# A change to a kernel

A Trainium2 kernel in raw Bass. Each change is traced through the code before it is run; then its result is given, and at the end why.

## The inputs

From the reference program:

~~~python
D_MODEL = 1024
BATCH = 1
SEQ = 256
DEPTH = 2
N_BRANCH = 4
A_HEADS = 4
A_HEAD_DIM = 128
A_WIDTH = A_HEADS * A_HEAD_DIM
IDX_HEADS = 4
IDX_DIM = 64
TOPK_MAX = 256
CB_WIDTH = 512
CB_CONV = 31
CC_WIDTH = 512
CC_CONV = 3
SB_HEADS = 4
SB_HEAD_DIM = 128
SB_WIDTH = SB_HEADS * SB_HEAD_DIM
D_FF = 2816
FFN_CONV = 3
ROPE_THETA = 500000.0
ROT_FRACTION_DIV = 4
BLOCK_Q = 128
NORM_EPS = 1e-6
SPLIT_SIZES = (A_WIDTH, A_WIDTH, A_WIDTH, IDX_HEADS * IDX_DIM, IDX_DIM, IDX_HEADS,
               2 * CB_WIDTH, 3 * CC_WIDTH, 3 * SB_WIDTH, N_BRANCH * D_MODEL)
N_IN = sum(SPLIT_SIZES)
RMS_EPS = 1e-6
Q_BLOCK = 128
MLA_HEADS = 4
MLA_NOPE = 64
MLA_ROPE = 32
MLA_V = 64
MLA_Q_LORA = 256
MLA_KV_LORA = 128
MLA_WIDTH = MLA_HEADS * MLA_V
ROPE_THETA_2 = 10000.0
GDN_HEADS = 4
GDN_DK = 128
GDN_DV = 128
GDN_CONV = 4
GDN_CHUNK = 64
GDN_WIDTH = GDN_HEADS * GDN_DV
MOBA_HEADS = 4
MOBA_DH = 64
MOBA_BLOCK = 256
MOBA_TOPK = 3
MOBA_WIDTH = MOBA_HEADS * MOBA_DH
T5_BUCKETS = 32
def setup_inputs(seed=0):
    out = dict(first_inputs(seed))
    for name, value in second_inputs(seed + 1).items():
        if name != "x":
            out[name + "_2"] = value
    return out
def setup_inputs(seed=0):
    import zlib
    import numpy as np
    out = dict(_drawn_inputs(seed))
    spreads = {}
    factors = {'g_qa': 6.894,
     'g_ka': 6.419,
     'cb_ln_b': 5.441,
     'norm_w_2': 8.0,
     'mla_q_norm_2': 8.0,
     'mla_w_uq_2': 2.901,
     'mla_kv_norm_2': 8.0,
     'gdn_norm_w_2': 8.0,
     't5_table_2': 4.911,
     'final_norm_w_2': 2.782}
    for name, (base, spread) in spreads.items():
        noise = np.random.default_rng([zlib.crc32(name.encode()), seed]).standard_normal(out[name].shape)
        drawn = base * np.exp(spread * noise) if base else spread * noise
        out[name] = __import__('jax').numpy.asarray(drawn.astype(out[name].dtype))
    for name, factor in factors.items():
        out[name] = (out[name] * factor).astype(out[name].dtype)
    return out
~~~

## The kernel

This version passes the check below. Parts that the changes do not touch are left out, as marked.

~~~python
from contextlib import ExitStack
import numpy as np
import concourse.bass as bass
from concourse import mybir
F32 = mybir.dt.float32
F32R = mybir.dt.float32r
I32 = mybir.dt.int32
ALU = mybir.AluOpType
ACT = mybir.ActivationFunctionType
AX = mybir.AxisListType
P = 128
S = 256
D = 1024
# ... lines 14 to 17 left out
PART = 2 * 512
NPART = 4
# ... lines 20 to 38 left out
NCN = _at
MIX_IN = (("glu_b", "chans", 4, 2372), ("glu_a", "chans", 4, 1860), ("idx", "toks", 324, 1536), ("aq", "toks", 512, 0),
          ("ak", "toks", 512, 512), ("av", "toks", 512, 1024), ("sq", "chans", 4, 4420), ("sk", "chans", 4, 4932),
          ("sv", "toks", 512, 5444), ("gc", "chans", 4, 3396), ("xc", "chans", 4, 3908), ("gb", "chans", 4, 2884))
# ... lines 43 to 54 stand in the diff
    return mix0(l) + MIX_PARTS
def two0(l):
    return mix0(L) + l * TWO_PARTS
CONV_TAPS = [[0], [1], [2], [3], [4], [5, 6], [7], [8], [9], [10], [11, 12], [13], [14], [15], [16], [17, 18], [19], [20],
# ... lines 59 to 63 left out
        "indexer": [28, 51, 67, 67, 67, 67, 67, 67, 80, 80, 80, 80, 80, 88, 104, 105, 105, 105, 105, 107],
        "sparse": [42, 42, 42, 59, 78, 85, 85, 94, 101, 102, 109, 121, 135, 140, 146, 149],
        "stick": [100, 105, 107, 113],
        "short": [89, 89, 94, 97],
# ... lines 68 to 79 stand in the diff
    for task, places in plan.items():
        for step, place in enumerate(places):
            out.setdefault(place, []).append((task, step))
    return out
# ... lines 84 to 97 left out
        self.sems, self.table, self.bank, self.left = sems, {}, {}, {}
        self.first = True
# ... lines 100 to 102 left out
    def up(self, name):
        self.count[name] += 1
        return self.sems[name], 1
    def now(self, name):
        return self.sems[name], self.count[name]
    def put(self, name, *key):
        self.table[key] = self.now(name)
    def at(self, *key):
        return self.table.get(key, (None, 0)) if self.first else self.table[key]
# ... lines 112 to 117 left out
SEMS = ("hi.a", "lo.v", "first.p", "second.p", "init.v",
# ... lines 119 to 125 left out
def build(nc, a, out):
    ctx = ExitStack()
    with ctx:
        def sb(name, shape, dt=F32):
            return ctx.enter_context(nc.sbuf_tensor(name, shape, dt))
        def sem(name):
            return ctx.enter_context(nc.semaphore("s_" + name.replace(".", "_")))
        banks = [ctx.enter_context(nc.psum_tensor(f"bank{i}", [P, 512], F32)) for i in range(8)]
        ring = sb("ring", [P, NSLOT, SLOT])
        whi = sb("whi", [P, NPART, PART], F32R)
        wlo = sb("wlo", [P, NPART, PART], F32R)
# ... lines 137 to 140 left out
        hhi, hlo = hboth[:, 0], hboth[:, 1]
# ... lines 142 to 146 left out
        xn = sb("xn", [P, 2, D])
        st = sb("st", [P, 512])
# ... lines 149 to 153 left out
        first = ExitStack()
# ... lines 155 to 158 left out
        second = ExitStack()
        second.enter_context(nc.sbuf_tensor("below", [P, 13312], F32))
# ... lines 161 to 166 left out
        def part2(o, n):
            return w2[:, o:o + n]
# ... lines 169 to 174 left out
        def two(ap):
            return ap.rearrange("p (c s) -> p c s", c=2)
        def paired(ap):
            return ap.rearrange("p (c s) -> p s c", c=2)
        def ordered(ap):
            return ap.rearrange("p (u s c) -> p u c s", c=2, s=P)
# ... lines 181 to 186 left out
        def blocks(ap):
            return ap.rearrange("p (t n) -> p t n", t=2)
        def cols(h):
            return slice(h * P, h * P + P)
# ... lines 191 to 215 left out
        F = [(fhi[:, q], flo[:, q]) for q in range(2)]
        big = part2(0, 8192)
        bufA, bufB, bufC, bufD, bufE, bufF, bufG, bufH, bufI, bufJ = (
            part2(8192 + 1024 * i, 1024) for i in range(10))
        yT = c4(part2(18432, 2048))
        gm = part2(20480, 1536)
        bia = c4(part2(22016, 1024))
        toepB, flipB = bufE[:, :], bufC[:, 896:1024]
# ... lines 224 to 233 stand in the diff
        lgm = [bufC[:, :], bufD[:, :]]
        cqT = bufE[:, 0:512].rearrange("p (k s) -> p k s", k=2)
        ckT = bufE[:, 512:768]
        qmT, kmT = c4(bufF[:, :]), c4(bufG[:, :])
        cq, ck = c4(gm[:, 0:512]), c4(gm[:, 512:1024])
        cv = blocks(gm[:, 1024:1536])
        xw = blocks(part2(18432, 2048))
        mgs, cgs, zs = c4(big[:, 0:2 * S]), c4(big[:, 2 * S:4 * S]), c4(big[:, 4 * S:8 * S])
        qc, kc, vc = (c4(big[:, o * S:(o + 4) * S]) for o in (8, 12, 16))
        ktk1, ke0 = big[:, 22 * S:24 * S], big[:, 24 * S:26 * S]
        vb = blocks(big[:, 28 * S:32 * S])
# ... lines 245 to 256 left out
        Ut = blocks(flat(qc))
        Sst = [gs[:, h // 2, h % 2] for h in range(4)]
# ... lines 259 to 261 left out
        def cell(n):
            o = cell_at[0]
            cell_at[0] += n
            return st[:, o:o + n]
        def th(ap):
# ... lines 267 to 273 stand in the diff
        pk, nk, r3 = (th(cell(8)) for _ in range(3))
        ea = cell(4)
        t4a, t4b = th(cell(8)), th(cell(8))
        assert cell_at[0] <= 512
        SEM = {n: sem(n) for n in SEMS}
        DMA = {n: sem("dma_" + n) for n in DMAS}
        s_slot = [sem(f"slot{i}") for i in range(NSLOT)]
        V = Values(SEM)
        up, now, put, at = V.up, V.now, V.put, V.at
# ... lines 283 to 300 left out
        def load(src, cuts):
            for c in cuts:
                parts.append((len(loads),) + c)
            assert src.shape[1] * src.shape[2] <= SLOT
            loads.append((src, src.shape[1], src.shape[2]))
        def load_k8(w, c0, c1):
            for k in (0, 4):
                load(w[:, k:k + 4, c0:c1], [(0, 2, 0, c1 - c0), (2, 4, 0, c1 - c0)])
# ... lines 309 to 312 left out
        for l in range(L):
# ... lines 314 to 316 left out
            for _, bi, name, _ in BRANCHES:
                wo = by_k(a[name][l])
                for hf in range(2):
                    c0 = 5956 + 1024 * bi + 512 * hf
                    load_k8(w, c0, c0 + 512)
                    load(wo[:, :, 512 * hf:512 * hf + 512], [(0, 2, 0, 512), (2, 4, 0, 512)])
# ... lines 323 to 325 left out
            for i in range(6):
                for name in ("w_ffn_gate", "w_ffn_up"):
                    load_k8(by_k(a[name][l]), 512 * i, min(512 * i + 512, FF))
                for i_ in {0: (), 5: (4, 5)}.get(i, (i - 1,)):
                    for k in range(4 * i_, min(4 * i_ + 4, 22), 2):
                        load_wide(by_k(a["w_ffn_down"][l]), k)
# ... lines 332 to 341 stand in the diff
        parts_of = {}
        for j, p_ in enumerate(parts):
            parts_of.setdefault(p_[0], []).append(j)
        def part_raw(j):
            i, k0, k1, c0, c1 = parts[j]
            _, k, n = loads[i]
            return ring[:, i % NSLOT, 0:k * n].rearrange("p (k n) -> p k n", k=k)[:, k0:k1, c0:c1]
        def part_of(buf, j):
            _, k0, k1, c0, c1 = parts[j]
            return buf[:, j % NPART, 0:(k1 - k0) * (c1 - c0)].rearrange("p (k n) -> p k n", k=k1 - k0)
# ... lines 352 to 354 left out
            def take(self, e, kind, *key):
                b = self.turn[kind] % 4 + (4 if kind == "s" else 0)
                self.turn[kind] += 1
                for left in V.left.get(self.held[b], {}).values():
                    e.wait_ge(*left)
                self.held[b], V.bank[key] = key, b
                return banks[b]
        def bank(*key):
            return banks[V.bank.get(key, 0)]
        def leave(name, *key):
            V.left.setdefault(key, {})[name] = now(name)
        def tensor(e):
# ... lines 367 to 371 left out
            def turn(o, i_):
                n = i_.shape[0]
                return e.transpose(o, i_, ident[0:n, 0:n])
            def awake(bk, n):
                for _ in range(n):
                    group(bk[:, 0:P], [(onesb[:, :], onesb[:, :])])
            def low_ready(j):
                e.wait_ge(*at("lo", j))
            def chans(j, held, n, src, k0, opens, closes, mid=None):
                wh, wl = part_of(whi, j), part_of(wlo, j)
                sh, sl = src
                kn = wh.shape[1]
                e.wait_ge(SEM["hi.a"], j + 1)
# ... lines 385 to 390 left out
                done.then_inc(*up("first.p"))
# ... lines 392 to 399 left out
                done.then_inc(*up("second.p"))
            def toks(j, held, n, src, k0, opens, closes, mid=None):
                wh, wl = part_of(whi, j), part_of(wlo, j)
                sh, sl = src
                kn = wh.shape[1]
                e.wait_ge(SEM["hi.a"], j + 1)
                for u in range(2):
                    for k in range(kn):
                        for s_ in (sh, sl):
                            done = e.matmul(held[u][:, 0:n], s_[:, k0 + k, cols(u)], paired(wh[:, k, 0:n]), stop=False,
                                            start=opens and k == 0 and s_ is sh, skip_group_check=True)
                done.then_inc(*up("first.p"))
                if mid:
                    mid()
                low_ready(j)
                for u in range(2):
                    for k in range(kn):
                        done = e.matmul(held[u][:, 0:n], sh[:, k0 + k, cols(u)], paired(wl[:, k, 0:n]), start=False, stop=closes,
                                        skip_group_check=True)
                done.then_inc(*up("second.p"))
            def turn_norm(name, l, tb):
                for g in range(2):
                    bk = ps.take(e, "s", "nT", name, l, tb, g)
                    e.wait_ge(DMA["id"], 16)
                    e.wait_ge(*at("xn", name, l, tb, g))
# ... lines 425 to 428 left out
            def last_pairs(j, acc, pairs, tag, l, following):
                for tb in range(2):
                    for n, ((sh, sl), k0, ready) in enumerate(pairs):
                        for nh in range(2):
                            part = j + 2 * n + nh
                            wh, wl = part_of(whi, part), part_of(wlo, part)
                            if tb == 0:
                                e.wait_ge(SEM["hi.a"], part + 1)
# ... lines 437 to 446 left out
                            else:
                                done.then_inc(*up("first.p"))
# ... lines 449 to 451 left out
                            if tb == 1:
                                done.then_inc(*up("second.p"))
# ... lines 454 to 458 left out
            def chans_first(j, held_of, name, l, mid, after):
                held = []
                def products(i, tb, blocks_):
                    wh = part_of(whi, j + i)
# ... lines 463 to 472 left out
                for i in range(4):
                    e.wait_ge(SEM["hi.a"], j + i + 1)
                    e.wait_ge(*at("hlo", name, l, 0, i // 2))
# ... lines 476 to 479 left out
                for i in range(4):
                    e.wait_ge(*at("hlo", name, l, 1, i // 2))
# ... lines 482 to 484 left out
                    wl = part_of(wlo, j + i)
# ... lines 486 to 633 left out
            hh = (hhi, hlo)
            def mix_p(l):
# ... lines 636 to 638 left out
                def between(j):
                    return lambda: side.run(MIX_AT.get(2 * (j - mix0(l)), ()))
                def behind(j):
                    side.run(MIX_AT.get(2 * (j - mix0(l)) + 1, ()))
                for name, kind, n, _ in MIX_IN:
# ... lines 644 to 648 left out
                    held = [ps.take(e, "s" if name == "glu_a" else "m", name, l, i) for i in range(2)]
# ... lines 650 to 654 left out
                for key, _, name, q in BRANCHES:
                    for hf in range(2):
                        held = [ps.take(e, "m", name, "gate", l, hf, i) for i in range(2)]
# ... lines 658 to 662 left out
                        held = [ps.take(e, "m", name, l, hf, i) for i in range(2)]
# ... lines 664 to 677 left out
            def ffn_p(l):
# ... lines 679 to 688 left out
                for i6 in range(6):
                    n = 4 if i6 < 5 else 2
                    for name in ("gate", "up"):
# ... lines 692 to 697 left out
                        held = [ps.take(e, "m" if i6 else "s", name, l, i6, i) for i in range((n + 1) // 2)]
# ... lines 699 to 708 left out
            def bias_p(l):
                for h in range(4):
                    yield h
                    bk = ps.take(e, "s", "bias", h)
                    e.wait_ge(DMA["bi"], 64)
                    e.wait_ge(DMA["fl"], 16)
# ... lines 715 to 730 stand in the diff
                group(bk[:, 8:12], [(onesb[:, :], gv[:, 0])]).then_inc(*up("decay.p"))
                put("decay.p", "gsum", l)
                yield 3
                for tb in range(2):
# ... lines 735 to 737 left out
                    for h in range(4):
                        done = turn(bk[:, cols(h)], gc[:, tb, h:h + 1].to_broadcast([P, P]))
                    done.then_inc(*up("decay.p"))
# ... lines 741 to 750 left out
            def latent_p(l):
# ... lines 752 to 795 left out
                for tb in range(2):
                    yield 9 + tb
                    if tb == 0:
                        e.wait_ge(*at("cqk", "in", l))
# ... lines 800 to 827 left out
            def others_p(l):
# ... lines 829 to 833 left out
                for tb in range(2):
                    yield 2 + tb
                    bk = ps.take(e, "s", "vT", l, tb)
                    e.wait_ge(*at("vc", l))
                    for h in range(4):
                        done = turn(bk[:, cols(h)], vc[:, h, cols(tb)])
                    done.then_inc(*up("others.p"))
# ... lines 841 to 846 left out
                done.then_inc(*up("others.p"))
                put("others.p", "egT", l)
            def delta_p(l):
                yield 0
                e.wait_ge(*at("kc", l))
# ... lines 852 to 962 left out
            def two_p(l):
                j = two0(l)
                side = Tasks(others=others_p(l), decay=decay_p(l), delta=delta_p(l), latent=latent_p(l),
                             **({"bias": bias_p(l)} if l == 0 else {}))
                def between(j):
                    return lambda: side.run(TWO_AT.get(2 * (j - two0(l)), ()))
                def behind(j):
                    side.run(TWO_AT.get(2 * (j - two0(l)) + 1, ()))
                for name, _, _ in TWO_IN:
# ... lines 972 to 991 stand in the diff
                        for i in range(4):
                            values_and_gate(j, heldv, heldg, 2 * i, i == 0, i == 3, between(j))
# ... lines 994 to 1003 stand in the diff
                            j += 1
                    put("second.p", name, "done", l)
                acc = {}
                for n, c in enumerate(OUT_ORDER):
                    if n == 2:
                        last_pairs(j, acc, [(hh, 2 * c_, ("fin", l, c_)) for c_ in OUT_ORDER[2:]], "two", l,
# ... lines 1010 to 1012 left out
                    src, k0 = {0: (W0, 0), 3: (W3, 0)}.get(c, (hh, 2 * c))
# ... lines 1014 to 1019 left out
            def values_and_gate(j, hv, hg, k0, opens, closes, mid):
                wh, wl = part_of(whi, j), part_of(wlo, j)
                e.wait_ge(SEM["hi.a"], j + 1)
                for half_ in range(2):
# ... lines 1024 to 1034 left out
                    if half_ == 0:
                        done.then_inc(*up("first.p"))
                        mid()
                        low_ready(j)
                done.then_inc(*up("second.p"))
            e.wait_ge(SEM["init.v"], 1)
# ... lines 1041 to 1047 left out
        def scalar(e):
            cut = [0]
            def split_hi(j):
# ... lines 1051 to 1055 left out
                if j >= NPART:
                    e.wait_ge(SEM["first.p"], j - NPART + 1)
                    e.wait_ge(*at("lo", j - NPART))
                e.activation(part_of(whi, j), part_raw(j), ACT.Copy).then_inc(*up("hi.a"))
# ... lines 1060 to 1063 left out
            def square_a(name, l, x_in, tb):
                for nh in range(2):
# ... lines 1066 to 1069 left out
                    e.activation(flat(sgb[:, 2 * nh:2 * nh + 2]), x[:, tb, 512 * nh:512 * nh + 512], ACT.Square, scale=1.0 / 32,
                                 accum_out=st[:, q:q + 1]).then_inc(*up("norm.a"))
                put("norm.a", "xsq", name, l, tb)
            def high_a(name, l, tb, g):
                bk = bank("nT", name, l, tb, g)
                e.wait_ge(*(at("weighed", tb, g) if name == "mix" and l == 0 else at("nT", name, l, tb, g)))
                e.activation(hhi[:, 4 * g:4 * g + 4, cols(tb)], heads(bk[:, :]), ACT.Copy).then_inc(*up("norm.a"))
                put("norm.a", "hhi", name, l, tb, g)
            def scale_a(name, l, src):
# ... lines 1079 to 1081 left out
                e.activation(xn[:, 1, 0:512], src[:, 1, 0:512], ACT.Copy, scale=st[:, 7:8]).then_inc(*up("norm.a"))
# ... lines 1083 to 1110 left out
            def probs_a(name, l, tb, tag, lg, s0):
                g = heads(lg[tb])[:, :, 0:P * (tb + 1)]
                e.wait_ge(*at(tag, "max", l, tb))
                for h in range(4):
                    e.activation(g[:, h], g[:, h], ACT.Exp, bias=st[:, s0 + h:s0 + h + 1],
                                 accum_out=st[:, s0 + 4 + h:s0 + 5 + h]).then_inc(*up(name))
                put(name, tag, "exp", l, tb)
            def probsT_a(name, l, tag, war):
                for tb, kb in ((0, 0), (1, 0), (1, 1)):
# ... lines 1120 to 1123 left out
                    e.activation(pt[tb][kb].rearrange("p h k -> p (h k)"), bk[:, :], ACT.Copy).then_inc(*up(name))
# ... lines 1125 to 1370 left out
            def taps_a(l):
                for i, tag in enumerate(("kc", "qc", "vc")):
                    yield i
                    for p_ in range(2):
                        d2 = flat((kc, qc, vc)[i][:, 2 * p_:2 * p_ + 2])
                        e.wait_ge(*at("taps", l, tag, p_))
                        e.activation(d2, d2, ACT.Silu).then_inc(*up("taps.a"))
                        put("taps.a", tag, "half", l, p_)
                    put("taps.a", tag, l)
            def decay_a(l):
                yield 0
                e.activation(ea, prm("alog", l), ACT.Exp).then_inc(*up("decay.a"))
                e.wait_ge(*at("t4a", l))
                e.activation(t4b, t4a, ACT.Abs).then_inc(*up("decay.a"))
                e.wait_ge(*now("decay.a"))
                e.activation(t4b, t4b, ACT.Exp, scale=-1.0).then_inc(*up("decay.a"))
                e.activation(ebn, bg[:, :, 0:4], ACT.Exp, scale=-1.0).then_inc(*up("decay.a"))
                e.wait_ge(*now("decay.a"))
                e.activation(t4b, t4b, ACT.Ln, bias=1.0).then_inc(*up("decay.a"))
# ... lines 1390 to 1392 left out
                e.activation(egc, gc, ACT.Exp).then_inc(*up("decay.a"))
                put("decay.a", "egc", l)
                e.activation(edl0, edl0, ACT.Exp).then_inc(*up("decay.a"))
                put("decay.a", "edl", l)
                yield 3
                for tb in range(2):
                    e.wait_ge(*at("Dm", "in", l, tb))
                    e.activation(Dm[:, tb], Dm[:, tb], ACT.Exp).then_inc(*up("decay.a"))
                    put("decay.a", "Dm", l, tb)
            def pair_out_a(l, tag, c0):
                for tb in range(2):
                    bk = bank(tag, "out", l, tb)
                    e.wait_ge(*at(tag, "out", l, tb))
                    e.activation(yT[:, c0:c0 + 2, cols(tb)], heads(bk[:, 0:2 * P], 2), ACT.Copy).then_inc(*up("latent.a"))
                    put("latent.a", tag, "out", "in", l, tb)
                    leave("latent.a", tag, "out", l, tb)
            def latent_a(l):
                yield 0
                for tb in range(2):
                    s0 = 16 + 8 * tb
                    e.wait_ge(*at("m0", "in", l, tb))
                    e.activation(mtmp[:, tb, 0:256], m0[:, tb, 0:256], ACT.Square,
                                 accum_out=st[:, s0:s0 + 1]).then_inc(*up("latent.a"))
                    e.activation(bufC[:, 512 + 128 * tb:640 + 128 * tb], m0[:, tb, 256:384], ACT.Square,
                                 accum_out=st[:, s0 + 1:s0 + 2]).then_inc(*up("latent.a"))
# ... lines 1418 to 1426 left out
                e.activation(ckT, bank("ckT", l)[:, 0:S], ACT.Copy, scale=prm("kvn2", l)).then_inc(*up("latent.a"))
                leave("latent.a", "ckT", l)
                put("latent.a", "ckT", "in", l)
                for tb in range(2):
# ... lines 1431 to 1433 left out
                    e.activation(km[tb][:, :, 0:64], kv[:, :, 0:64], ACT.Copy).then_inc(*up("latent.a"))
                    put("latent.a", "km", l, tb)
                    e.activation(heads(vm[tb]), kv[:, :, 64:128], ACT.Copy).then_inc(*up("latent.a"))
                    leave("latent.a", "ukv", l, tb)
                yield 4
                for tb in range(2):
                    for i, dst in enumerate((qmT, kmT)):
                        bk = bank("qmT", l, tb, i)
                        e.wait_ge(*at("qmT", l, tb, i))
                        if tb == 0 and i == 0:
                            e.wait_ge(*at("taps", l, "vc", 1))
                        e.activation(dst[0:96, :, cols(tb)], heads(bk[0:96, :]), ACT.Copy).then_inc(*up("latent.a"))
# ... lines 1446 to 1455 left out
            def squares_a(name, l, src, dst, tag):
                if tag == "qc":
                    e.wait_ge(*at("kc", "sums", l))
# ... lines 1459 to 1465 left out
            def delta_a(l):
                yield 1
                squares_a("delta.a", l, kc, ksq, "kc")
                for lv in range(1, 7):
# ... lines 1470 to 1476 left out
                    e.activation(Mm[r], by64(bank("M", l, lv))[r], ACT.Copy).then_inc(*up("delta.a"))
# ... lines 1478 to 1481 left out
                e.activation(WT[:, :, cols(1)], heads(bank("W", l)[:, :]), ACT.Copy).then_inc(*up("delta.a"))
                leave("delta.a", "W", l)
                put("delta.a", "WT", l)
                for tb in range(2):
# ... lines 1486 to 1490 left out
                    e.activation(o4[:, :, cols(tb)], heads(bk[:, :]), ACT.Copy).then_inc(*up("delta.a"))
                    leave("delta.a", "o", l, tb)
                put("delta.a", "o4", l)
            def outs_a(l):
                for step, c in enumerate(OUT_ORDER):
# ... lines 1496 to 1504 left out
                    e.activation(dst, yT[:, 2 * c:2 * c + 2], ACT.Copy).then_inc(*up("outs.a"))
                    put("outs.a", "fin", "hi", l, c)
            def two_a(l):
# ... lines 1508 to 1512 left out
                side = Tasks(taps=taps_a(l), others=others_a(l), decay=decay_a(l), delta=delta_a(l), latent=latent_a(l),
                             outs=outs_a(l))
                def silu_a(dst, *key):
# ... lines 1516 to 1522 stand in the diff
                        j += 1
                    if name in ("kc", "qc", "vc"):
                        n = ("kc", "qc", "vc").index(name)
                        def last_tap(c, src):
                            wc = 4 * ((4, 0, 8)[n] + c) + 3
                            e.activation(two((kc, qc, vc)[n][:, c]), src, ACT.Copy,
                                         scale=prm("gdn_w", l, wc, wc + 1)).then_inc(*up("two.a"))
                        e.wait_ge(*at(name, "done", l))
                        if name == "kc":
                            e.wait_ge(*at("z4", l))
                            for c in range(4):
                                e.activation(two(gdp[:, c // 2, c % 2, 3:259]), sides(bank(name, l, c))[0],
                                             ACT.Copy).then_inc(*up("two.a"))
                                put("two.a", "kc_high", l, c)
                        for i in range(2):
                            if name == "kc":
# ... lines 1539 to 1543 left out
                            bk = bank(name, l, i)
                            e.wait_ge(*at("taps", l, "kc" if name == "qc" else "qc", i))
                            e.activation(split(gdp[:, i, :, 3:259]), ordered(bk[:, :]), ACT.Copy).then_inc(*up("two.a"))
                            for u in range(2):
# ... lines 1548 to 1563 stand in the diff
                        for i, dst in enumerate((cq, ck)):
                            if i == 0:
                                e.wait_ge(*at(name, "done", l))
                            e.activation(split(dst), ordered(bank(name, l, i)[:, :]), ACT.Copy,
                                         scale=(0.125, 1.0)[i]).then_inc(*up("two.a"))
                            leave("two.a", name, l, i)
                        put("two.a", "cqk", "in", l)
                    elif name == "cvg":
                        for tb in range(2):
                            if tb == 0:
                                e.wait_ge(*at(name, "done", l))
                            e.activation(cv[:, tb], bank("cv", l, tb)[:, 0:256], ACT.Copy).then_inc(*up("two.a"))
# ... lines 1576 to 1612 left out
            for tb in range(2):
                e.wait_ge(*at("xw", tb, 1))
                e.wait_ge(*at("xrs", "out", 0, tb))
                e.activation(xn[:, tb, 512:1024], xw[:, tb, 512:1024], ACT.Copy,
                             scale=st[:, 6 + tb:7 + tb]).then_inc(*up("norm.a"))
                put("norm.a", "y", tb, 1)
                e.wait_ge(*at("y", tb, 1))
                e.dma_start(out[0, tb * P:tb * P + P, 512:1024], xn[:, tb, 512:1024]).then_inc(DMA["out"], 16)
        def vector(e):
            def split_lo(j):
                if j >= len(parts):
                    return
                e.wait_ge(SEM["hi.a"], j + 1)
                if j >= NPART:
                    e.wait_ge(SEM["second.p"], j - NPART + 1)
                e.tensor_tensor(part_of(wlo, j), part_raw(j), part_of(whi, j), ALU.subtract).then_inc(*up("lo.v"))
# ... lines 1629 to 1641 left out
            def sums_v(name, l, tb):
                e.wait_ge(*at("xsq", name, l, tb))
                e.scalar_tensor_tensor(out=st[:, 4 + tb:5 + tb], in0=st[:, 2 * tb:2 * tb + 1], scalar=1e-6,
                                       in1=st[:, 2 * tb + 1:2 * tb + 2], op0=ALU.add, op1=ALU.add).then_inc(*up("norm.v"))
                put("norm.v", "xss", name, l, tb)
            def low_v(name, l, tb, g):
                bk = bank("nT", name, l, tb, g)
                e.wait_ge(*at("hhi", name, l, tb, g))
# ... lines 1650 to 1653 left out
            def scale_v(name, l, tb, g, src):
# ... lines 1655 to 1658 left out
                e.tensor_scalar(xn[:, tb, c], src[:, tb, c], st[:, 6 + tb:7 + tb], None, ALU.mult).then_inc(*up("norm.v"))
# ... lines 1660 to 1682 left out
            def norm_v(name, l, adds, j0):
                def add(tb, nh):
                    add_v(adds[0], adds[3], adds[1], adds[2], tb, nh)
                def weigh(tb, nh):
# ... lines 1687 to 1689 left out
                    e.tensor_tensor(xn[:, tb, c], x[:, tb, c], rowg[:, c], ALU.mult).then_inc(*up("norm.v"))
# ... lines 1691 to 1710 left out
            def rope_v(name, v, nh, hd, cos, sin, tmp):
                x1, x2 = v[:, :, 0:hd], v[:, :, hd:2 * hd]
                c, s_ = bc(cos, [P, nh, hd]), bc(sin, [P, nh, hd])
# ... lines 1714 to 1792 left out
            def conv_v(l):
# ... lines 1794 to 1848 left out
                hi, lo = F[PAIR["yb"]]
# ... lines 1850 to 1909 left out
            def sparse_v(l):
# ... lines 1911 to 1938 left out
                for tb in range(2):
                    e.wait_ge(*at("ya", "hi", l, tb))
                    hi, lo = F[PAIR["ya"]]
# ... lines 1942 to 1945 left out
            def stick_v(l):
# ... lines 1947 to 1955 left out
                for g in range(2):
                    e.wait_ge(*at("yd", "hi", l, g))
                    hi, lo = F[PAIR["yd"]]
# ... lines 1959 to 1962 left out
            def short_v(l):
# ... lines 1964 to 1983 left out
                hi, lo = F[PAIR["yc"]]
                e.tensor_tensor(lo, yc, hi, ALU.subtract).then_inc(*up(name))
                put(name, "yc", l)
            def mix_v(l):
# ... lines 1988 to 2022 left out
                def merged_low(q):
                    e.wait_ge(*at("mhi", l, q))
                    e.tensor_tensor(split(hlo[:, 2 * q:2 * q + 2]), ordered3(mer1[:, 2 * q:2 * q + 2]),
                                    split(hhi[:, 2 * q:2 * q + 2]), ALU.subtract).then_inc(*up("mix.v"))
# ... lines 2027 to 2064 left out
            def ffn_v(l):
# ... lines 2066 to 2068 left out
                for i6 in range(6):
# ... lines 2070 to 2104 left out
                    for i in range(n // 2):
                        y2 = fy[:, 2 * i:2 * i + 2]
                        e.tensor_tensor(split(y2), split(y2), ordered(bank("up", l, i6, i)[:, :]), ALU.mult).then_inc(*up("ffn.v"))
                        leave("ffn.v", "up", l, i6, i)
                        put("ffn.v", "fy", l, i6, i)
                        e.wait_ge(*at("f", "hi", l, i6, i))
# ... lines 2111 to 2124 left out
            def four_taps(l, i, p_):
                tag, dst, c0 = (("kc", kc, 4), ("qc", qc, 0), ("vc", vc, 8))[i]
                last = [at("gdp", l, tag, p_)] * 2
                for k4 in range(3):
                    for u in range(2):
                        c = 2 * p_ + u
                        wv = prm("gdn_w", l, (c0 + c) * 4 + k4, (c0 + c) * 4 + k4 + 1)
                        e.wait_ge(*last[u])
                        e.scalar_tensor_tensor(out=dst[:, c], in0=gdp[:, p_, u, k4:k4 + S], scalar=wv, in1=dst[:, c],
                                               op0=ALU.mult, op1=ALU.add).then_inc(*up("taps.v"))
                        last[u] = now("taps.v")
                put("taps.v", "taps", l, tag, p_)
            def taps_v(l):
                for i in range(3):
                    yield i
                    four_taps(l, i, 1)
# ... lines 2141 to 2151 stand in the diff
                e.wait_ge(*at("ea", l))
                e.scalar_tensor_tensor(out=t4a, in0=t4a, scalar=0.0, in1=t4b, op0=ALU.max, op1=ALU.add).then_inc(*up(name))
                e.wait_ge(*now(name))
                e.scalar_tensor_tensor(out=gv, in0=t4a, scalar=-1.0, in1=bc(ea, [P, 2, 4]), op0=ALU.mult,
# ... lines 2156 to 2174 left out
            def latent_v(l):
# ... lines 2176 to 2191 left out
                for tb in range(2):
# ... lines 2193 to 2205 left out
                    e.tensor_copy(km[tb][:, :, 64:96], bc(m0[:, tb, 384:416], [P, 4, 32])).then_inc(*up(name))
# ... lines 2207 to 2219 left out
            def others_v(l):
                name = "others.v"
                yield 0
                e.wait_ge(*at("qc", "sums", l))
                e.tensor_scalar(tflat(ss[:, 1]), bank("qc", "sums", l)[:, 0:8], 1e-6, None, ALU.add).then_inc(*up(name))
# ... lines 2225 to 2252 left out
            def delta_v(l):
# ... lines 2254 to 2259 left out
                e.wait_ge(*at("kc", "sums", l))
                e.tensor_scalar(tflat(ss[:, 0]), bank("kc", "sums", l)[:, 0:8], 1e-6, None, ALU.add).then_inc(*up(name))
# ... lines 2262 to 2292 left out
                for tb, dst, by in ((0, ke0, edl0), (1, ktk1, cw1)):
                    e.wait_ge(*at("kc", "turned", l, tb))
                    e.tensor_tensor(heads(dst), heads(bank("kc", "turned", l, tb)[:, :]), bc(by, [P, 4, P], 2),
                                    ALU.mult).then_inc(*up(name))
# ... lines 2297 to 2329 left out
                e.tensor_copy(gs, bank("dS", l)[:, :].rearrange("p (t a d) -> p t a d", t=2, a=2)).then_inc(*up(name))
# ... lines 2331 to 2367 left out
            def outs_v(l):
                for step, c in enumerate(OUT_ORDER):
                    yield step
                    y2 = yT[:, 2 * c:2 * c + 2]
                    if c in (1, 2):
                        hi, lo = hhi[:, 2 * c:2 * c + 2], hlo[:, 2 * c:2 * c + 2]
                    else:
# ... lines 2375 to 2377 left out
                        e.tensor_tensor(y2, y2, g, ALU.mult).then_inc(*up("outs.v"))
                        put("outs.v", tag, "gated", l)
                    e.wait_ge(*at("fin", "hi", l, c))
                    e.tensor_tensor(lo, y2, hi, ALU.subtract).then_inc(*up("outs.v"))
                    put("outs.v", "fin", l, c)
            def two_v(l):
                e.memset(gdp[:, :, :, 0:3], 0.0).then_inc(*up("two.v"))
                put("two.v", "z4", l)
                j = two0(l)
# ... lines 2387 to 2393 stand in the diff
                        j += 1
                    if name == "kc":
                        for c in range(4):
# ... lines 2397 to 2401 left out
                    if name in ("kc", "qc", "vc"):
                        four_taps(l, ("kc", "qc", "vc").index(name), 0)
# ... lines 2404 to 2445 left out
        def gpsimd(e):
# ... lines 2447 to 2510 left out
            e.wait_ge(SEM["init.v"], 2)
# ... lines 2512 to 2519 left out
        def sync(e):
# ... lines 2521 to 2540 left out
            for tb in range(2):
                e.wait_ge(*at("y", tb, 0))
                e.dma_start(out[0, tb * P:tb * P + P, 0:512], xn[:, tb, 0:512]).then_inc(DMA["out"], 16)
# ... lines 2544 to 2547 left out
        V.first = False
# ... lines 2549 to 2567 left out
    def put(name, m):
        o, w = CN[name]
        c[0:m.shape[0], o:o + w] = m
# ... lines 2571 to 2598 left out
    return c, oh, np.ascontiguousarray(np.eye(P, dtype=np.float32)[::-1])
def pack_params(a):
    cols = []
# ... lines 2602 to 2618 left out
def in_pairs(w, *blocks):
    w = w.copy()
    for c0, n in blocks:
        b = w[..., c0:c0 + n]
        w[..., c0:c0 + n] = b.reshape(*b.shape[:-1], n // 2, 2).swapaxes(-1, -2).reshape(b.shape)
    return w
BIGS = ["x", "w_in", "w_oa", "w_ob", "w_oc", "w_od", "w_merge", "w_ffn_gate", "w_ffn_up", "w_ffn_down",
        "w_in_2", "mla_w_uq_2", "mla_w_ukv_2", "w_out_2", "t5_table_2"]
def kernel(**inputs):
    import concourse.bacc as bacc
    from concourse.bass_utils import run_bass_kernel_spmd
# ... lines 2630 to 2636 stand in the diff
    feed["final_w"] = np.ascontiguousarray(np.broadcast_to(h["final_norm_w_2"][None, :], (P, D)))
    feed["params"], feed["gains"] = pack_params(h)
    rows = np.stack([h["g_ffn"][0], h["g_mix"][1], h["g_ffn"][1], h["norm_w_2"][0], h["norm_w_2"][1]])
    feed["norm_rows"] = np.ascontiguousarray(np.broadcast_to(rows[:, None, :], (len(NORMS), P, D)))
    feed["consts"], feed["onehot"], feed["flip"] = shape_constants()
    nc = bacc.Bacc("TRN2", target_bir_lowering=False, num_devices=1)
    a, arrays = {}, {}
    for n, v in feed.items():
# ... lines 2645 to 2654 left out
~~~

## The check

Each version is built for the chip and then run in the instruction-level simulator with its race detector on. The run must end, and the outputs must be finite and agree with the reference within bounds. A version can fail by a data race, a semaphore race, a deadlock, NaN or inf, wrong values, a read of memory that it has not written, or a refusal by the build. The simulator fills memory that was never written with NaN and refuses most reads of bytes that still belong to an earlier tile.

## Change 1, to the kernel above

~~~diff
--- before.py
+++ after.py
@@ -43,12 +43,12 @@
 BRANCHES = (("yc", 2, "w_oc", 0), ("yd", 3, "w_od", 1), ("ya", 0, "w_oa", 0), ("yb", 1, "w_ob", 1))
 PAIR = {_key: _q for _key, _, _, _q in BRANCHES}
 BEFORE = {BRANCHES[_n + 2][0]: BRANCHES[_n][2] for _n in range(2)}
-TWO_IN = (("kc", 1184, 1696), ("ba", 2720, 2728), ("qc", 672, 1184), ("m0", 0, 416), ("vc", 1696, 2208),
-          ("cqk", 2728, 3240), ("cvg", 3240, 3752), ("mg", 416, 672), ("z", 2208, 2720))
+TWO_IN = (("kc", 1192, 1704), ("m0", 0, 424), ("qc", 680, 1192), ("vc", 1704, 2216),
+          ("cqk", 2728, 3240), ("cvg", 3240, 3752), ("mg", 424, 680), ("z", 2216, 2728))
 OUT_ORDER = (0, 3, 1, 2)
 MIX_PARTS = 48 + 4 * 12 + 8
 FFN_PARTS = 70
-TWO_PARTS = 41
+TWO_PARTS = 40
 def mix0(l):
     return l * (MIX_PARTS + FFN_PARTS)
 def ffn0(l):
@@ -68,12 +68,12 @@
 }
 TWO_PLAN = {
         "bias": [5, 5, 5, 6],
-        "taps": [12, 20, 34],
-        "others": [28, 34, 41, 41, 53],
-        "decay": [10, 10, 11, 12],
-        "delta": [17, 18, 20, 20, 30, 30, 36, 37, 39, 41, 43, 46, 46, 48, 48, 50, 51, 52, 53, 54, 55, 62, 65, 66, 66],
-        "latent": [26, 29, 30, 34, 36, 37, 39, 43, 46, 53, 54, 65, 66],
-        "outs": [58, 66, 71, 71],
+        "taps": [12, 26, 32],
+        "others": [31, 34, 39, 39, 51],
+        "decay": [16, 16, 20, 22],
+        "delta": [26, 27, 29, 29, 32, 32, 35, 36, 37, 39, 41, 44, 44, 46, 46, 48, 49, 50, 51, 52, 53, 60, 63, 64, 64],
+        "latent": [18, 23, 25, 28, 34, 35, 37, 41, 44, 51, 52, 63, 64],
+        "outs": [56, 64, 69, 69],
 }
 def by_place(plan):
     out = {}
@@ -224,10 +224,9 @@
         gdp = part2(8192 + 5120, 1036).rearrange("p (r c s) -> p r c s", r=2, c=2)
         wuq = bufD[:, 0:768].rearrange("p (k n) -> p k n", k=2)
         wukv = bufC[:, 0:512]
-        gs = xn[:, :, 736:992].rearrange("p t (a d) -> p t a d", a=2)
-        rows8 = part2(23040, S)[0:8]
+        gs = xn[:, :, 744:1000].rearrange("p t (a d) -> p t a d", a=2)
         m0 = xn[:, :, 0:416]
-        mtmp = xn[:, :, 416:1024]
+        mtmp = xn[:, :, 424:1024]
         qm = [heads(b[:, 0:384]) for b in (bufA, bufB)]
         km = [heads(b[:, 384:768]) for b in (bufA, bufB)]
         vm = [bufA[:, 768:1024], bufB[:, 768:1024]]
@@ -267,7 +266,7 @@
             return ap.rearrange("p (t h) -> p t h", t=2)
         def tflat(ap):
             return ap.rearrange("p t h -> p (t h)")
-        bg = st[:, 128:144].rearrange("p (t n) -> p t n", t=2)
+        bg = xn[:, :, 416:424]
         ebn, gv, gc, egc = (th(cell(8)) for _ in range(4))
         edl0, cw1 = (cell(4) for _ in range(2))
         ss, rs = (cell(16).rearrange("p (q t h) -> p q t h", q=2, t=2) for _ in range(2))
@@ -332,10 +331,7 @@
         for l in range(L):
             w = by_k(a["w_in_2"][l])
             for name, c0, c1 in TWO_IN:
-                if name == "ba":
-                    load(w[:, :, c0:c1], [(0, 8, 0, 8)])
-                else:
-                    load_k8(w, c0, c1)
+                load_k8(w, c0, c1)
             for i in OUT_ORDER:
                 load_wide(by_k(a["w_out_2"][l]), 2 * i)
         assert len(parts) == two0(L)
@@ -715,16 +711,8 @@
                     group(bk[:, 0:S], [(flipB, toepB[:, h * S:(h + 1) * S])]).then_inc(*up("bias.p"))
                     put("bias.p", "bias", h)
             def decay_p(l):
-                yield 0
-                bk = ps.take(e, "s", "bg", l)
-                e.wait_ge(*at("rows8", l))
-                for tb in range(2):
-                    done = turn(bk[:, 8 * tb:8 * tb + 8], rows8[:, cols(tb)])
-                done.then_inc(*up("decay.p"))
-                put("decay.p", "bg", l)
                 yield 2
                 bk = ps.take(e, "s", "gsum", l)
-                awake(bk, 6)
                 e.wait_ge(*at("gv", l))
                 for tb in range(2):
                     group(bk[:, 4 * tb:4 * tb + 4], [(con("tri"), gv[:, tb])])
@@ -972,20 +960,6 @@
                     if name == "kc":
                         chans_first(j, lambda u: ps.take(e, "m", name, l, u), "two", l, between, behind)
                         j += 4
-                    elif name == "ba":
-                        bk = ps.take(e, "s", name, l)
-                        wh, wl = part_of(whi, j), part_of(wlo, j)
-                        e.wait_ge(SEM["hi.a"], j + 1)
-                        for k in range(8):
-                            for s_ in (hhi, hlo):
-                                done = e.matmul(bk[0:8, 0:S], wh[:, k, :], paired(s_[:, k, :]),
-                                                start=k == 0 and s_ is hhi, stop=False)
-                        done.then_inc(*up("first.p"))
-                        low_ready(j)
-                        for k in range(8):
-                            done = e.matmul(bk[0:8, 0:S], wl[:, k, :], paired(hhi[:, k, :]), start=False, stop=k == 7)
-                        done.then_inc(*up("second.p"))
-                        j += 1
                     elif name == "cvg":
                         heldv = [ps.take(e, "m", "cv", l, i) for i in range(2)]
                         heldg = ps.take(e, "m", "cg", l)
@@ -994,10 +968,10 @@
                             behind(j)
                             j += 1
                     else:
-                        held = [ps.take(e, "m", name, l, i) for i in range(1 if name == "mg" else 2)]
+                        held = [ps.take(e, "s" if name == "m0" else "m", name, l, i) for i in range(1 if name == "mg" else 2)]
                         for i in range(4):
                             if name == "m0":
-                                toks(j, held, 416, hh, 2 * i, i == 0, i == 3, between(j))
+                                toks(j, held, 424, hh, 2 * i, i == 0, i == 3, between(j))
                             else:
                                 chans(j, held, 2 * len(held), hh, 2 * i, i == 0, i == 3, between(j))
                             behind(j)
@@ -1516,7 +1490,7 @@
                     e.activation(split(dst), ordered(bank(*key)[:, :]), ACT.Silu).then_inc(*up("two.a"))
                     leave("two.a", *key)
                 for n, (name, _, _) in enumerate(TWO_IN):
-                    for i in range(1 if name == "ba" else 4):
+                    for i in range(4):
                         side.run(TWO_AT.get(2 * (j - two0(l)), ()))
                         split_to(j + 4)
                         side.run(TWO_AT.get(2 * (j - two0(l)) + 1, ()))
@@ -1548,16 +1522,11 @@
                                 last_tap(2 * i + u, ordered(bk[:, :])[:, u])
                             put("two.a", "gdp", l, name, i)
                             leave("two.a", name, l, i)
-                    elif name == "ba":
-                        e.wait_ge(*at(name, "done", l))
-                        e.activation(two(rows8), ordered(bank(name, l)[0:8, 0:S])[:, 0], ACT.Copy).then_inc(*up("two.a"))
-                        put("two.a", "rows8", l)
-                        leave("two.a", name, l)
                     elif name == "m0":
                         for tb in range(2):
                             if tb == 0:
                                 e.wait_ge(*at(name, "done", l))
-                            e.activation(m0[:, tb], bank(name, l, tb)[:, 0:416], ACT.Copy).then_inc(*up("two.a"))
+                            e.activation(xn[:, tb, 0:424], bank(name, l, tb)[:, 0:424], ACT.Copy).then_inc(*up("two.a"))
                             put("two.a", "m0", "in", l, tb)
                             leave("two.a", name, l, tb)
                     elif name == "cqk":
@@ -2141,11 +2110,7 @@
             def decay_v(l):
                 name = "decay.v"
                 yield 0
-                e.wait_ge(*at("bg", l))
-                e.tensor_copy(bg, blocks(bank("bg", l)[:, 0:16])).then_inc(*up(name))
-                put(name, "bg", "in", l)
-                leave(name, "bg", l)
-                e.wait_ge(*now(name))
+                e.wait_ge(*at("m0", "in", l, 1))
                 e.tensor_tensor(t4a, bg[:, :, 4:8], bc(prm("dtb", l), [P, 2, 4]), ALU.add).then_inc(*up(name))
                 put(name, "t4a", l)
                 yield 1
@@ -2387,7 +2352,7 @@
                 side = Tasks(taps=taps_v(l), others=others_v(l), decay=decay_v(l), delta=delta_v(l), latent=latent_v(l),
                              outs=outs_v(l), **({"bias": bias_v(l)} if l == 0 else {}))
                 for name, _, _ in TWO_IN:
-                    for i in range(1 if name == "ba" else 4):
+                    for i in range(4):
                         side.run(TWO_AT.get(2 * (j - two0(l)), ()))
                         split_to(j + 4)
                         side.run(TWO_AT.get(2 * (j - two0(l)) + 1, ()))
@@ -2630,7 +2595,9 @@
     h = {k: np.asarray(v) for k, v in inputs.items()}
     feed = {n: np.ascontiguousarray(h[n]) for n in BIGS}
     feed["w_in"] = in_pairs(feed["w_in"], *((c0, n) for _, kind, n, c0 in MIX_IN if kind == "toks"))
-    feed["w_in_2"] = in_pairs(feed["w_in_2"], (0, 416), (3240, 256))
+    w = feed["w_in_2"]
+    feed["w_in_2"] = in_pairs(np.concatenate([w[..., 0:416], w[..., 2720:2728], w[..., 416:2720], w[..., 2728:]], -1),
+                              (0, 424), (3240, 256))
     for n in ("w_merge", "w_ffn_down", "w_out_2"):
         feed[n] = in_pairs(feed[n], (0, 512), (512, 512))
     feed["pos"] = np.ascontiguousarray(h["positions"][0].reshape(2, P).T)
~~~

### Trace

1. The diff, hunk by hunk.
 - `TWO_IN`: "ba" goes, "m0" widens to 424 columns and moves to second place; offsets change. `TWO_PARTS` 41 to 40.
 - `TWO_PLAN`: new places.
 - Views: `gs` at xn 744:1000, `rows8` removed, `mtmp` at xn 424:1024, `bg` at xn 416:424 instead of st 128:144.
 - Loads: the "ba" load goes.
 - `decay_p`: step 0, the bank "bg" and `awake` go.
 - `two_p`: the "ba" branch goes; m0 takes "s" banks, `toks` with n=424.
 - `two_a`: rows8 copy goes; m0 copy writes xn[:, tb, 0:424].
 - `decay_v`: waits on ("m0","in",l,1) instead of "bg".
 - Loops run 4 trips for every name. Host: columns 2720:2728 are moved to 416:424, and pairing covers (0,424).

2. Host columns. New order: 0:416 old, 416:424 = old 2720:2728, then 424:2728 = old 416:2720, the rest unchanged. Old mg 416:672 becomes 424:680; qc 672 becomes 680:1192; kc 1192:1704; vc 1704:2216; z 2216:2728. cqk and cvg stay at 2728 and 3240. All match the new `TWO_IN`. Pairing of 424 puts columns 2s and 2s+1 at s and s+212; `toks` reads `paired(wh[:, k, 0:n])`, "p (c s) -> p s c" with c=2, s=212. Element (s,c) sits at c*212+s. in_pairs reshapes to (n/2,2), swaps, so position c*212+s holds original 2s+c. The read order s,c therefore yields the original order. 424 is even, so ba columns land in bank columns 416:424 in order.

3. Parts and slots. Parts: eight names of 4 parts less none: 8*4=32, then out loads 4 `load_wide`. Old count 41 = 8*4 + 1 + 8, so each `load_wide` gives 2 parts. New: 32+8 = 40, agreeing with the constant and the assert `len(parts) == two0(L)`. Part size for m0: 2*424=848, under 1024; the load is 4*424=1696, smaller than the 4*512 loads. Bank: 424 fp32 = 1696 bytes, within 2048.

4. Does kc still feed `chans_first` first? It remains first, 4 parts. In `chans`, widths for cqk etc. are unaltered. `part_raw` uses parts' cuts, with no dependence on "ba".

5. PSUM pools. m0 takes two "s" banks, 4 to 7, at parts 4..7, held open across `between` side tasks. Do side tasks during m0 take s banks so that rotation reaches the held ones? m0 is parts 4..7, places 8..15. In the plan, places 8 to 15 hold only taps 12. For the tensor engine, `Tasks(others, decay, delta, latent, bias)` has no taps. Bias 5,5,5,6 precedes, during kc. So no s take falls between m0's parts. `take` waits on `V.left` of the former key: bias left by vector, or an earlier s bank, all under leave. The key "m0" is left by `leave("two.a", name, l, tb)`. The old "m" pool kept m banks; now kc takes four m banks, and qc takes two. qc needs kc's left entries, as before.

 Decay: step numbering. `decay` places [16,16,20,22], four steps: 0,1,2,3. decay_p yields 2 then 3; the Tasks class is left out, yet others_p yields 0.. and taps_v yields i, and delta_a starts with yield 1, so a generator may skip step numbers. decay_a yields 0 then more, 3.

6. Is the order of ScalarE and VectorE deadlock free around place 16? Place 16 = part 8, even, run before `split_to(j + 4)` of qc's first trip. On ScalarE, the m0 copy is issued after the loop over m0's four parts, thus before place 16. It waits `at("m0","done",l)`, put after part 7's second matmul set. That needs split parts up to 7, issued earlier: split_to(j+4) at j=7 gives to 11. Split 8..11 needs `first.p` of parts 4..7, which tensor provides, and lo of the same, which VectorE provides, both without waiting on ScalarE's m0 copy. Good.

 decay_a 0 in place 16: `at("t4a", l)` waits VectorE step 0; VectorE needs m0 in, already issued earlier. Step 1 of VectorE waits "ea" from ScalarE's step after t4b Ln. These sit at the same place in both streams; the ScalarE chain t4a -> ea -> VectorE gv runs forward. VectorE's prior entries include kc's four_taps, which wait gdp from ScalarE's kc stage, earlier in its stream; closed.

 Tensor: gsum at place 20 waits gv, from VectorE place 16. ok. Between place 16 and 20, tensor's qc parts 8, 9 use ring parts needing splits 8,9 that were issued by place 14. Fine. ScalarE at place 20, step 2, presumably waits gsum; splits up to part 13 were issued before it (trip for j=9 splits to 13), and tensor reaches place 20 within part 10. `between(j)` is called with 2*(j-two0), after the first products of part 10; closed.

7. Overlaps in xn. xn[:, :, 0:416] m0, 416:424 bg, mtmp from 424, gs 744:1000. The old mtmp began at 416 and gs at 736, so mtmp-relative gs offset is 320 in both. mtmp width is 600 instead of 608. `latent_a` uses `mtmp[:, tb, 0:256]`; vector lines using mtmp are left out. Old gs 736:992 left 992:1024 as mtmp 576:608. Could a left-out line use mtmp up to 608? Then it would want 8 columns more than the view now has. The gs shift by exactly 8, relative offset preserved, is consistent with uses up to 576 (424+576=1000); the rest is not printed.

8. Is xn free when ScalarE writes it? The xn readers are the norm transposes; m0 in the passing code waited only for "m0 done". Tensor's m0 matmuls follow kc's `chans_first`, which waits hlo for all, derived from bank nT after the turns read xn. "m0 done" is a tensor completion after those turns, in program order, with matmuls completing in order per the Trainium skill's TensorE page. So transposes have read xn. Other readers of xn: the norm's `scale_a` and `scale_v`, which read it earlier. Previous layer: gs and bg of layer 0 were read before the layer-1 norm rewrote xn; bg readers in layer 0 are VectorE t4a and ScalarE `ebn` from bg. The next writer is VectorE's `weigh` in `norm_v`, long after: the layer-1 norm depends on the output projection which depends on delta, which depends on ebn; closed by data.

9. ScalarE `ebn` reads bg, written by ScalarE itself (m0 copy). Formerly VectorE's "bg in" was transitively behind t4a. Now `at("t4a", l)` came after VectorE's wait on m0 in tb 1, and ScalarE waited for t4a before Abs; t4a's signal implies "two.a" m0 tb 1 count, and semaphore counting covers tb 0. Is any remaining use of ("bg","in") printed? None; left-out 2156 to 2174 and 1390 to 1392 cannot be checked. "bg" in st 128:144 being freed harms nothing.

 bg shape: xn[:, :, 416:424] is [P,2,8], sliced 0:4, 4:8. `ebn` [P,2,4] matches. Activation with a 3-D strided pattern is ordinary.

10. Does m0's earlier position meet readers or writers of mtmp/bufs earlier? Latent step 0 moves to place 18 from 26. It writes bufC[:, 512+...] (512:768) and mtmp. bufC holds `flipB` at 896:1024 and `wukv` at 0:512, disjoint. bufE holds toepB while bias products run; cqT also in bufE 0:768, written later at latent step 1, place 23. Bias ran at place 6; tensor's cq transposes at later places follow it in order, and the ScalarE write of cqT waits on a tensor result, so closed. wuq/wukv DMA loads are left out.
 gdp sits at bufF/bufG (8192+5120), and qmT at bufF is guarded by `at("taps", l, "vc", 1)` in latent step 4. Latent step 4 is place 34, taps step 2 is place 32: VectorE's vc high half is issued first. vc now is parts 12..15, so its ScalarE gdp copy is issued before place 32; closed. Taps steps 12, 26: step 0 "kc" at place 12, after kc; step 1 "qc" at 26, qc being parts 8..11, done by place 24. But qc's copy into gdp waits on `("taps", l, "kc", i)`: step 0 at place 12 precedes. vc's copies wait on qc taps, i=1 at place 26, before 32. Closed.

11. Delta at 26: step 0 squares kc. "others" at 31 on vc/qc: vc copies finish at ScalarE place 32; others step 0 uses "qc sums" at 31, qc Silu half at place 26; fine. others step 2 at 39 waits `vc`, put by taps at 32; closed. cqk latent: steps 9,10 at 51,64 wait "cqk in" (parts 16..19, ready by 40). `mg` parts 24..27 by place 56 equals outs 56; z by 64 equals outs step 1 at 64. ScalarE stage code runs after place 55 and before 56: fine.

12. Riskiest: `decay_v` reading bg straight after ScalarE's copy, closed by `e.wait_ge(*at("m0", "in", l, 1))`. The removed `awake(bk, 6)` only writes columns the group's start later overwrites. The unprinted mtmp uses and squeezed plan leave some doubt. The forecast is a pass.

Verdict before the run: it passes the check (chance of passing: 77 in 100).

### Result

The version passed the check. It also gave the right result on a Trainium2 chip.

## Why change 1 passed

A near version failed with a data race:

~~~text
PsumBankConflict: PSUM bank conflict (core 0): DVE READ(bank7) and the earlier Activation READ(bank7) both use PSUM bank 7, partitions 0-31, and nothing orders them: the earlier instruction is Activation instruction #688 and engine DVE is only synchronized with Activation instructions through #687.
Prior Instruction I-13288 : ACT Activation wait:S[s_second_p]>=356 out=[dt.float32@xn_set:[[2048, 128], [1, 416]]] in=[dt.float32@bank7_set:[[512, 128], [1, 416]], 0, 1, 0] func=ActivationFunctionType.Copy  update:S[s_two_a]++1
[cut]
~~~

From that version to this one:

~~~diff
--- before.py
+++ after.py
@@ -225,7 +225,7 @@
         wuq = bufD[:, 0:768].rearrange("p (k n) -> p k n", k=2)
         wukv = bufC[:, 0:512]
-        gs = xn[:, :, 736:992].rearrange("p t (a d) -> p t a d", a=2)
+        gs = xn[:, :, 744:1000].rearrange("p t (a d) -> p t a d", a=2)
         m0 = xn[:, :, 0:416]
-        mtmp = xn[:, :, 416:1024]
+        mtmp = xn[:, :, 424:1024]
         qm = [heads(b[:, 0:384]) for b in (bufA, bufB)]
         km = [heads(b[:, 384:768]) for b in (bufA, bufB)]
@@ -267,5 +267,5 @@
         def tflat(ap):
             return ap.rearrange("p t h -> p (t h)")
-        bg = st[:, 128:144].rearrange("p (t n) -> p t n", t=2)
+        bg = xn[:, :, 416:424]
         ebn, gv, gc, egc = (th(cell(8)) for _ in range(4))
         edl0, cw1 = (cell(4) for _ in range(2))
@@ -1527,5 +1527,5 @@
                             if tb == 0:
                                 e.wait_ge(*at(name, "done", l))
-                            e.activation(m0[:, tb], bank(name, l, tb)[:, 0:416], ACT.Copy).then_inc(*up("two.a"))
+                            e.activation(xn[:, tb, 0:424], bank(name, l, tb)[:, 0:424], ACT.Copy).then_inc(*up("two.a"))
                             put("two.a", "m0", "in", l, tb)
                             leave("two.a", name, l, tb)
@@ -2111,10 +2111,5 @@
                 name = "decay.v"
                 yield 0
-                e.wait_ge(*at("m0", "done", l))
-                for tb in range(2):
-                    e.tensor_copy(bg[:, tb], bank("m0", l, tb)[:, 416:424]).then_inc(*up(name))
-                    leave(name, "m0", l, tb)
-                put(name, "bg", "in", l)
-                e.wait_ge(*now(name))
+                e.wait_ge(*at("m0", "in", l, 1))
                 e.tensor_tensor(t4a, bg[:, :, 4:8], bc(prm("dtb", l), [P, 2, 4]), ALU.add).then_inc(*up(name))
                 put(name, "t4a", l)
~~~

The change is most exposed where `decay_v` fetches the eight ba columns that now sit in the m0 banks at 416:424.

In this version only ScalarE's printed copy takes them out: `e.activation(xn[:, tb, 0:424], bank(name, l, tb)[:, 0:424], ACT.Copy)`. `bg = xn[:, :, 416:424]` is SBUF, and VectorE waits `e.wait_ge(*at("m0", "in", l, 1))`. That is the count of the second copy; the first copy increments the same semaphore earlier, so both are covered.

The near version waited only on `("m0", "done", l)`, a TensorE event, then ran `e.tensor_copy(bg[:, tb], bank("m0", l, tb)[:, 416:424])`. ScalarE was copying columns 0:416 of the same bank under the same event. The message shows this: Activation #688 reads bank7, width 416, after `S[s_second_p]>=356`, while DVE is ordered only through #687. The wait on "done" stands only in the tb 0 trip, so that is likely the tb 0 copy.

The columns were disjoint and both accesses were reads. The deciding rule is the Trainium skill's PSUM page: two engines on one bank and quadrant collide, reads against reads included. The message reports the same conflict.

The trace in hindsight. Steps 9 and 12 decided it, with the wait on ("m0","in",l,1), but they treat it as a write before a read and never name two engines reading one PSUM bank.

False: step 10, "cqT also in bufE 0:768": it is 0:512, and `ckT` takes 512:768. Step 11, "Delta at 26: step 0 squares kc": `delta_a` yields 1 before `squares_a`, so the squares are step 1, at place 27. Step 11, "latent steps 9,10 at 51,64": the plan gives 51 and 52, and the printed wait on "cqk in" stands only in the tb 0 trip, step 9. Step 12, awake "only writes columns the group's start later overwrites": it writes 0:128, while the printed gsum groups write 0:12.

Steps 5, 6, 7 and 9 lean on left-out lines: `Tasks`, `split_to`, where "ea" is put, the `mtmp` uses, other waits on "bg". The pass settles the plan and those uses for the check; the chip's right result is reported separately.

To carry over. When a change packs two results into one PSUM bank, check that readers on different engines are ordered with each other, and not merely each with the matmul, even if they only read disjoint columns.
